# A change to a kernel

A Trainium2 kernel in raw Bass. Each change is traced through the code before it is run; then its result is given, and at the end why.

## The inputs

From the reference program:

~~~python
D_MODEL = 1024
BATCH = 1
SEQ = 256
DEPTH = 1
N_ATTN_HEADS = 8
SUB_HEAD_DIM = 64
V_HEAD_DIM = 2 * SUB_HEAD_DIM
ATTN_WIDTH = N_ATTN_HEADS * V_HEAD_DIM
ROPE_THETA = 10000.0
Q_BLOCK = 128
LAMBDA_BASE = 0.8
LAMBDA_AMP = 0.6
LAMBDA_RATE = 0.3
LRU_WIDTH = 1024
LRU_BLOCKS = 8
LRU_BLOCK_DIM = LRU_WIDTH // LRU_BLOCKS
CONV_WIDTH = 4
CONV_PAD_LEFT = (CONV_WIDTH - 1) // 2
CONV_PAD_RIGHT = CONV_WIDTH - 1 - CONV_PAD_LEFT
LRU_C = 8.0
N_DIRECTIONS = 2
N_GATED_BRANCHES = 2
PROJ_WIDTH = 3 * ATTN_WIDTH + 2 * LRU_WIDTH + N_GATED_BRANCHES * D_MODEL
SPLIT_POINTS = (ATTN_WIDTH, 2 * ATTN_WIDTH, 3 * ATTN_WIDTH,
                3 * ATTN_WIDTH + LRU_WIDTH, 3 * ATTN_WIDTH + 2 * LRU_WIDTH)
N_GROUPS = 4
EXPERTS_PER_GROUP = 4
N_EXPERTS = N_GROUPS * EXPERTS_PER_GROUP
TOP_K_IN_GROUP = 2
EXPERT_HIDDEN = 512
TOKEN_BLOCK = 128
RMS_EPS = 1e-6
DEPTH_2 = 2
HEAD_DIM = 64
N_HEADS = 4
BRANCH_WIDTH = N_HEADS * HEAD_DIM
N_BRANCHES = 4
MLA_Q_RANK = 192
MLA_V_DIM = 64
def setup_inputs(seed=0):
    out = dict(first_inputs(seed))
    for name, value in second_inputs(seed + 1).items():
        if name != "x":
            out[name + "_2"] = value
    return out
def setup_inputs(seed=0):
    import zlib
    import numpy as np
    out = dict(_drawn_inputs(seed))
    spreads = {}
    factors = {'q_norm_gain': 4.316,
     'k_norm_gain': 2.798,
     'lambda_k2': 5.161,
     'lru_ba': 8.0,
     'lru_bi': 5.261,
     'b_group_router': 4.428,
     'b_expert_router': 3.267,
     'mla_q_norm_2': 8.0,
     'mla_kv_norm_2': 8.0,
     'nsa_pos_2': 4.771,
     'nsa_b1_2': 8.0,
     'nsa_b2_2': 8.0,
     'b_merge_2': 8.0}
    for name, (base, spread) in spreads.items():
        noise = np.random.default_rng([zlib.crc32(name.encode()), seed]).standard_normal(out[name].shape)
        drawn = base * np.exp(spread * noise) if base else spread * noise
        out[name] = __import__('jax').numpy.asarray(drawn.astype(out[name].dtype))
    for name, factor in factors.items():
        out[name] = (out[name] * factor).astype(out[name].dtype)
    return out
~~~

## The kernel

This version passes the check below. Parts that the changes do not touch are left out, as marked.

~~~python
import math
from contextlib import ExitStack
import numpy as np
import concourse.bass as bass
from concourse import mybir
P = 128
SEQ = 256
NT = SEQ // P
D = 1024
NC = D // P
PROJ = 7168
HEADS = 8
# ... lines 13 to 15 left out
EXPERTS = 16
# ... lines 17 to 33 left out
DENSE, SPARSE = 3, 12
# ... lines 35 to 62 left out
    def done(self, instruction):
        instruction.then_inc(self.sem, 1)
        self.n += 1
        return instruction
    def wait(self):
        if self.n:
            self.eng.wait_ge(self.sem, self.n + self.base)
def two_blocks(nc, w, out, dbg=None):
    f32, f32r = mybir.dt.float32, mybir.dt.float32r
    ALU, ACT, AX = mybir.AluOpType, mybir.ActivationFunctionType, mybir.AxisListType
    ctx = ExitStack()
    with ctx:
# ... lines 75 to 84 left out
        mid_hi = sb("mid_high", [P, NC, SEQ], f32r)
        mid_lo = sb("mid_low", [P, NC, SEQ], f32r)
# ... lines 87 to 106 left out
        pairs = nc.dram_tensor("pairs", (2 * SEQ, D), f32, kind="Internal").ap()
# ... lines 108 to 135 left out
        block_free = [sem(f"block_free{p}") for p in range(2)]
# ... lines 137 to 195 left out
        hid_lo = sem("hidden_low")
# ... lines 197 to 218 left out
        def k_major(m, k0, c0, n=512):
            return m[k0:k0 + 512, c0:c0 + n].rearrange("(k p) n -> p k n", p=P)
        def matrix(m, order, n_last=512):
# ... lines 222 to 235 left out
        T_MOE = len(tiles)
# ... lines 237 to 256 left out
        def pair(g):
            return bank(2 * (g % 2), 2)
# ... lines 259 to 276 left out
        def low(dve, i, r=0):
            n = tiles[i][1]
            for part in range(2):
                cols = slice(2 * n * part, 2 * n * part + 2 * n)
                dve.wait_ge(hi_ready, halves_of(i, r) + part + 1)
                dve.tensor_tensor(lo_tile(i)[:, half_at(part, n)], raw_tile(i, n)[:, cols],
                                  hi_tile(i)[:, half_at(part, n)].bitcast(f32), ALU.subtract).then_inc(lo_ready, 1)
        def block_read(eng, g):
            eng.wait_ge(block_free[g % 2], g // 2 + 1)
# ... lines 286 to 298 left out
        def norm_act(act, k, half_ready):
# ... lines 300 to 302 left out
            nc.scalar.activation(xn[:, 0, :], x_tm[:, 0, :], ACT.Copy, scale=n_rs[:, 0:1]).then_inc(src_ready, 1)
# ... lines 304 to 349 left out
        def block_start(pe, g, rb=0):
            if g >= 2:
                pe.wait_ge(block_free[g % 2], g // 2 + rb)
# ... lines 353 to 389 left out
        def bc(a, shape):
            return a.unsqueeze(2).broadcast_to(shape)
# ... lines 392 to 476 left out
        def first_act(act):
# ... lines 478 to 484 left out
            def read_block(g):
                act.wait_ge(tile_used, halves_of(2 * g + 2))
                src = pair(g)
                if g < 2:
                    nc.scalar.activation(slot(0)[:, g * 1024:(g + 1) * 1024], src, ACT.Copy)\
                        .then_inc(block_free[g % 2], 1)
                elif g < 4:
                    nc.scalar.activation(slot(1)[:, (g - 2) * 1024:(g - 1) * 1024], src, ACT.Gelu_apprx_tanh)\
                        .then_inc(block_free[g % 2], 1)
                elif g < 10:
# ... lines 495 to 498 left out
                    nc.scalar.activation(dst[:, :, n:n + 512], src.rearrange("p (t n) -> p t n", t=NT), ACT.Copy)\
                        .then_inc(block_free[g % 2], 1)
                else:
# ... lines 502 to 507 left out
                    last.then_inc(block_free[g % 2], 1)
# ... lines 509 to 539 left out
            nc.scalar.activation(mid_hi[:, :, :], fm(5), ACT.Copy).then_inc(mid_hi_ready, 1)
# ... lines 541 to 571 left out
            for half in range(2):
                act.wait_ge(merged_ready, half + 1)
                cs4 = slice(4 * half, 4 * half + 4)
                nc.scalar.activation(mid_hi[:, cs4, :], merged[:, cs4, :], ACT.Copy).then_inc(mid_hi_ready, 1)
            for i in range(38, 41):
                high(act, i)
        def first_dve(dve):
# ... lines 579 to 682 left out
            for z, gain in enumerate(("qg", "kg")):
                g = prm(gain)
                for j, (tab, half) in enumerate((("cos", 0), ("sin", 1), ("sin", 0), ("cos", 1))):
                    own.done(dve.tensor_tensor(
                        rope_t[:, z, j, :, :], prm(tab).rearrange("p (t n) -> p t n", t=NT),
                        g[:, 32 * half:32 * half + 32].unsqueeze(1).broadcast_to([P, NT, 32]), ALU.mult))
            dve.wait_ge(lam_e, 1)
            own.done(dve.scalar_tensor_tensor(neg_lam, lam_x[:, 1:2], -LAM_INIT, lam_x[:, 0:1], ALU.add,
                                              ALU.subtract))
            dve.wait_ge(o_rt, 1)
            own.done(dve.reciprocal(rsq, ssq))
            for z in range(2):
                own.wait()
                xs = slot(4).rearrange("p (t h n) -> p t h n", t=NT, h=16)
                own.done(dve.tensor_tensor(slot(4).rearrange("p (m n) -> p m n", n=SUB),
                                           slot(10 + z).rearrange("p (m n) -> p m n", n=SUB),
                                           bc(rsq[:, 32 * z:32 * z + 32], [P, 32, SUB]), ALU.mult))
# ... lines 700 to 704 left out
                def table(j):
                    return rope_t[:, z, j, :, :].unsqueeze(2).broadcast_to([P, NT, 16, 32])
                for half, op in ((0, ALU.subtract), (1, ALU.add)):
# ... lines 708 to 720 left out
            def shift(g):
# ... lines 722 to 724 left out
                dve.tensor_reduce(a_nb, bank(4, 2).rearrange("p (s k) -> p s k", s=4), AX.X, ALU.max, negate=True)\
                    .then_inc(a_shift, 1)
            def output(g):
                hp, t = g // 2, g % 2
                dve.wait_ge(a_pv, g + 1)
                dve.tensor_tensor(o_tm[:, t, 2 * hp * VD:(2 * hp + 2) * VD].rearrange("p (h n) -> p h n", h=2),
                                  bank(7)[:, 0:2 * VD].rearrange("p (h n) -> p h n", h=2),
                                  bc(a_rs[:, 0:2], [P, 2, VD]), ALU.mult).then_inc(a_out, 1)
# ... lines 733 to 752 left out
            own.done(dve.tensor_reduce(ssq[:, 0:16], slot(7).rearrange("p (m n) -> p m n", n=VD), AX.X, ALU.add))
# ... lines 754 to 758 left out
            dve.tensor_tensor(slot(7).rearrange("p (m n) -> p m n", n=VD), slot(4).rearrange("p (m n) -> p m n", n=VD),
                              bc(rsq[:, 0:16], [P, 16, VD]), ALU.mult).then_inc(src_ready, 2)
# ... lines 761 to 765 left out
            for half in range(2):
                dve.wait_ge(mid_hi_ready, 2 + half)
                cs4 = slice(4 * half, 4 * half + 4)
                dve.tensor_tensor(mid_lo[:, cs4, :], merged[:, cs4, :], mid_hi[:, cs4, :].bitcast(f32), ALU.subtract)\
# ... lines 770 to 775 left out
        def gate_product(dve, g):
# ... lines 777 to 779 left out
            if g < 16:
                block_read(dve, 12 + g % 2)
                dve.tensor_tensor(m, pair(g), slot(9)[:, n:n + 1024], ALU.mult).then_inc(block_free[g % 2], 1)
            else:
                t = slot(7)[:, n:n + 1024]
                dve.tensor_tensor(t, pair(g), slot(8)[:, n:n + 1024], ALU.mult).then_inc(block_free[g % 2], 1)
                block_read(dve, g)
                dve.tensor_tensor(m, m, t, ALU.add).then_inc(merged_ready, 1)
        def add_block(dve, g, used, half):
            dve.wait_ge(tile_used, halves_of(used))
            xs = x_tm[:, :, 512 * half:512 * half + 512]
            dve.tensor_tensor(xs, xs, pair(g).rearrange("p (t n) -> p t n", t=NT), ALU.add)\
                .then_inc(block_free[g % 2], 1)
        M0, B0 = T_MOE, T_MOE // 2
        logits = slot(0)[:, 0:40].rearrange("p (t n) -> p t n", t=NT)
        silu_g, hid = slot(2)[:, 0:1024], slot(2)[:, 1024:2048]
        silu_s, hid_s = silu_g[:, 0:HIDDEN], hid[:, 0:HIDDEN]
        router_wh, router_wl = mid_hi[:, 7, 0:NC * 20], mid_lo[:, 7, 0:NC * 20]
        scratch_at = [64]
        def scratch(*dims):
            n = int(np.prod(dims))
            a = slot(0)[:, scratch_at[0]:scratch_at[0] + n]
            scratch_at[0] += n
            assert scratch_at[0] <= SLOT
            if len(dims) == 1:
                return a
            names = "abcd"[:len(dims)]
            return a.rearrange(f"p ({' '.join(names)}) -> p {' '.join(names)}", **dict(zip(names, dims)))
        g_dif, g_exp = scratch(2, 4), scratch(2, 4)
        e_dif, e_exp = scratch(2), scratch(2)
        w_top = [scratch(2), scratch(2)]
        cs = slot(1)[:, 0:NT * EXPERTS]
        cs_rank = slot(1)[:, 32:32 + NT * EXPERTS].rearrange("p (t r) -> p t r", t=NT)
        place_rank = slot(1)[:, 64:64 + NT * EXPERTS].rearrange("p (t r) -> p t r", t=NT)
        second_rank = slot(1)[:, 96:96 + NT * EXPERTS].rearrange("p (t r) -> p t r", t=NT)
        along, across = slot(1)[:, 128:256], slot(1)[:, 256:257]
        tie_row, row_of = slot(1)[:, 257:273], slot(1)[:, 273:275]
        below, ones = mid_hi[:, 6, 0:P], mid_hi[:, 6, P:2 * P]
        sel_r = mid_lo[:, 6, 0:NT * EXPERTS].rearrange("p (t e) -> p t e", t=NT)
        rows_r = mid_lo[:, 6, 32:32 + 2 * NT * EXPERTS].rearrange("p (t r z) -> p t r z", t=NT, z=2)
        one_hots = [m[:, 4:6, :] for m in (mid_hi, mid_lo)]
        y_stage = [tm(11)[:, b, :] for b in range(2)]
        PAIRS = SPARSE // 2
        def gate_at(i):
            return M0 + 6 if i == 0 else M0 + 4 + 6 * i
        def up_at(i):
            return gate_at(i) + 2
# ... lines 827 to 844 stand in the diff
        def item_tile(pe, i, out, k0, a_hi, a_lo, cols, first, final):
            for k in range(4):
                half_ready(pe, i, k)
                for q, (a, b) in enumerate(passes(a_hi, a_lo, i)):
# ... lines 849 to 851 left out
        def gather_chunk(pe, q, c):
# ... lines 853 to 866 left out
            if c == 3:
                for j in range(2):
                    for t in range(NT):
                        last = pe.matmul(bank(7)[:, 64 + 4 * q + 2 * j:66 + 4 * q + 2 * j],
                                         one_hots[q % 2][:, t, j * P:(j + 1) * P], rows_r[:, t, DENSE + 2 * q + j, :],
                                         start=(t == 0), stop=(t == 1))
                last.then_inc(place_mm, 1)
        def count_places(pe):
            pe.wait_ge(chosen, 1)
            at = bank(7)
            pe.matmul(at[:, 0:16], below, sel_r[:, 0, :], start=True, stop=False)
            pe.matmul(at[:, 0:16], ones, sel_r[:, 1, :], start=False, stop=True)
            pe.matmul(at[:, 16:32], below, sel_r[:, 1, :], start=True, stop=True)
            pe.matmul(at[:, 32:48], ones, sel_r[:, 0, :], start=True, stop=False)
            pe.matmul(at[:, 32:48], ones, sel_r[:, 1, :], start=False, stop=True).then_inc(counted, 1)
# ... lines 882 to 888 left out
        def item_down(pe, i):
            pe.wait_ge(s_lo, i + 1)
            for n in range(2):
                if i:
                    pe.wait_ge(s_out, 2 * i - 1 + n)
                else:
# ... lines 895 to 900 stand in the diff
            pe.wait_ge(turned_lo, 12)
            pe.wait_ge(router_split, 2)
            for t in range(NT):
                for k in range(NC):
                    for q, (a, b) in enumerate(((act_hi, router_wh), (act_hi, router_wl), (act_lo, router_wh))):
                        last = pe.matmul(bank(4)[:, t * 20:t * 20 + 20], a[:, k, t * P:(t + 1) * P],
                                         b[:, k * 20:(k + 1) * 20], start=(k == 0 and q == 0),
# ... lines 908 to 915 stand in the diff
            for c in range(2):
                gather_chunk(pe, 0, c)
            down_tile(pe, D_DOWN[0] + 1, DB_DOWN[0] + 1)
            for c in range(2, 4):
                gather_chunk(pe, 0, c)
            for i in range(SPARSE):
# ... lines 922 to 925 left out
                if i == 0:
                    pe.wait_ge(block_free[0], DB_DOWN[0] // 2 + 1)
# ... lines 928 to 947 left out
            for d in range(1, DENSE + 1):
                if d == 1:
                    pe.wait_ge(s_silu, SPARSE)
                    pe.wait_ge(s_hid, SPARSE)
                feature_tile(pe, D_GATE[d], DB_GATE[d], 0, act_hi, act_lo)
                if d == 1:
                    turn_hidden(pe, SPARSE - 1)
                feature_tile(pe, D_GATE[d] + 1, DB_GATE[d], 1, act_hi, act_lo)
# ... lines 956 to 970 stand in the diff
            elif M0 + n + 3 == T_LAYERS:
                pass
        def dense_silu(act, d):
            g = DB_GATE[d]
            act.wait_ge(tile_used, halves_of(D_GATE[d] + 2))
            if d == 1:
                act.wait_ge(s_hid, SPARSE)
            elif d:
                act.wait_ge(hid_lo, d)
            nc.scalar.activation(silu_g, pair(g), ACT.Silu).then_inc(block_free[g % 2], 1)
# ... lines 981 to 987 stand in the diff
            act.wait_ge(gathered, n + 1)
            for f in range(2):
                last = nc.scalar.activation(picked[q % 2][0][:, 2 * c + f, :], bank(5 + n % 2)[:, f * SEQ:(f + 1) * SEQ],
                                            ACT.Copy, scale=G2(2 * c + f))
# ... lines 992 to 997 left out
        def item_high(act, i):
            act.wait_ge(s_turn, i + 1)
            if i:
                act.wait_ge(tile_used, halves_of(down_at(i - 1) + 2))
            nc.scalar.activation(mid_hi[:, 0:4, 0:P], bank(4).rearrange("p (k t) -> p k t", k=4), ACT.Copy)\
                .then_inc(s_hi, 1)
        def item_out(act, i, n):
            act.wait_ge(tile_used, halves_of(down_at(i) + n + 1))
            if i >= 2 and n == 0:
                act.wait_ge(scattered[i % 2], 16 * (i // 2))
            nc.scalar.activation(y_stage[i % 2][:, 512 * n:512 * n + 512], bank(2 + n), ACT.Copy).then_inc(s_out, 1)
        def moe_act(act):
            def half_of_x(half):
                if half:
                    high(act, M0 + 1)
                block_read(act, 18 + half)
            norm_act(act, 1, half_of_x)
            nc.scalar.activation(router_wh, prm("router_w"), ACT.Copy).then_inc(router_split, 1)
            turn_act(act, 2, act_hi, G2)
            high(act, M0 + 2)
# ... lines 1018 to 1023 stand in the diff
                    nc.scalar.activation(g_exp, g_dif, ACT.Exp).then_inc(route_exp, 1)
                if n == 1:
                    dense_silu(act, 0)
# ... lines 1027 to 1034 stand in the diff
                if n == 5:
                    pick_high(act, 2)
                    pick_high(act, 3)
            for i in range(SPARSE):
                q, more = i // 2, i % 2 == 0 and i // 2 + 1 < PAIRS
                for n in range(6 if i else 4):
                    feed_moe(act, high, gate_at(i) - M0 + n)
# ... lines 1042 to 1049 left out
            for d in range(1, DENSE + 1):
                for n in range(6):
                    feed_moe(act, high, D_GATE[d] - M0 + n)
                    if d == 1 and n == 0:
                        item_high(act, SPARSE - 1)
                    if n == 1:
# ... lines 1056 to 1062 stand in the diff
            dve.wait_ge(tile_used, halves_of(D_UP[d] + 2))
            dve.wait_ge(block_free[g_gate % 2], g_gate // 2 + 1)
            if d == 1:
# ... lines 1066 to 1073 stand in the diff
            dve.wait_ge(block_free[before % 2], before // 2 + 1)
            for t in range(NT):
                xs = x_tm[:, t, 512 * n:512 * n + 512]
                c = cs[:, t * EXPERTS:t * EXPERTS + 1] if d == 0 else cs_rank[:, t, d - 1:d]
                last = dve.scalar_tensor_tensor(xs, pair(g)[:, t * 512:(t + 1) * 512], c, xs, ALU.mult, ALU.add)
            last.then_inc(block_free[g % 2], 1)
        def first_match(dve, own, values, best, out4):
            tie, top = scratch(2, 4), scratch(2)
            own.done(dve.tensor_tensor(tie, values, bc(best, [P, NT, 4]), ALU.is_equal))
            own.wait()
            own.done(dve.tensor_tensor(tie, tie, prm("first").unsqueeze(1).broadcast_to([P, NT, 4]), ALU.mult))
            own.wait()
            own.done(dve.tensor_reduce(top, tie, AX.X, ALU.max))
# ... lines 1087 to 1094 stand in the diff
            own.wait()
            gl = logits[:, :, 0:4]
            own.done(dve.tensor_reduce(g_max, gl, AX.X, ALU.max))
            own.wait()
            dve.tensor_tensor(g_dif, gl, bc(g_max, [P, NT, 4]), ALU.subtract).then_inc(route_exp, 1)
            first_match(dve, own, gl, g_max, g_one)
            mix, es = scratch(2, 4, 4), scratch(2, 4)
            own.done(dve.tensor_tensor(mix, logits[:, :, 4:20].rearrange("p t (g e) -> p t e g", g=4),
                                       g_one.unsqueeze(2).broadcast_to([P, NT, 4, 4]), ALU.mult))
            own.wait()
            own.done(dve.tensor_reduce(es, mix, AX.X, ALU.add))
            own.wait()
            m1, m2, one1, one2, es2 = scratch(2), scratch(2), scratch(2, 4), scratch(2, 4), scratch(2, 4)
# ... lines 1108 to 1114 stand in the diff
            own.wait()
            dve.wait_ge(route_exp, 2)
            dve.tensor_tensor(e_dif, m2, m1, ALU.subtract).then_inc(route_exp, 1)
            first_match(dve, own, es2, m2, one2)
            either, second = scratch(2, 4), scratch(2, 4, 4)
            own.done(dve.tensor_tensor(either, one1, one2, ALU.add))
            own.wait()
            own.done(dve.tensor_tensor(sel_r.rearrange("p t (g e) -> p t g e", g=4), bc3(g_one),
# ... lines 1123 to 1129 stand in the diff
            own.wait()
            dve.wait_ge(route_exp, 4)
            w1, w2 = w_top
            own.done(dve.scalar_tensor_tensor(w1, e_exp, 1.0, g_sum, ALU.add, ALU.mult))
            own.wait()
# ... lines 1135 to 1137 left out
            own.done(dve.tensor_tensor(cw, one1, bc(w1, [P, NT, 4]), ALU.mult))
            own.wait()
            own.done(dve.tensor_tensor(cw2, one2, bc(w2, [P, NT, 4]), ALU.mult))
            own.wait()
            own.done(dve.tensor_tensor(cw, cw, cw2, ALU.add))
            own.wait()
# ... lines 1144 to 1153 stand in the diff
            table, is_rank = scratch(E, E), scratch(E, E)
            wide = scratch(2, E, E)
            dve.wait_ge(counted, 1)
            own.done(dve.scalar_tensor_tensor(key, bank(7)[:, 32:48], float(E), tie_row, ALU.mult, ALU.add))
            own.done(dve.scalar_tensor_tensor(place, bank(7)[:, 0:32].rearrange("p (t e) -> p t e", t=NT), 1.0,
                                              sel_r.bitcast(f32), ALU.add, ALU.mult))
            own.wait()
            own.done(dve.tensor_tensor(table, key.unsqueeze(1).broadcast_to(square),
                                       key.unsqueeze(2).broadcast_to(square), ALU.is_gt))
            own.done(dve.tensor_scalar(place, place, -1.0, None, ALU.add))
            own.wait()
            own.done(dve.tensor_reduce(rank, table, AX.X, ALU.add))
            own.wait()
            own.done(dve.tensor_tensor(is_rank, along[:, 0:E].unsqueeze(2).broadcast_to(square),
                                       rank.unsqueeze(1).broadcast_to(square), ALU.is_equal))
            own.wait()
            own.done(dve.tensor_tensor(table, is_rank, along[:, 0:E].unsqueeze(1).broadcast_to(square), ALU.mult))
            own.wait()
# ... lines 1172 to 1191 stand in the diff
            for t in range(NT):
                for j in range(2):
                    r = DENSE + 2 * q + j
                    last = dve.tensor_scalar(one_hots[q % 2][:, t, j * P:(j + 1) * P], along, place_rank[:, t, r:r + 1],
                                             None, ALU.is_equal)
            last.then_inc(one_hot, 1)
        def pick_low(dve, n):
            q, c = n // 4, n % 4
            dve.wait_ge(picked_hi, n + 1)
            for f in range(2):
                k = 2 * c + f
                last = dve.scalar_tensor_tensor(picked[q % 2][1][:, k, :], bank(5 + n % 2)[:, f * SEQ:(f + 1) * SEQ],
                                                G2(k), picked[q % 2][0][:, k, :].bitcast(f32), ALU.mult, ALU.subtract)
            last.then_inc(picked_lo, 1)
        def pair_places(dve, own, q):
            sums, at = scratch(4), scratch(2)
# ... lines 1208 to 1220 left out
        def item_low(dve, i):
            dve.wait_ge(s_hi, i + 1)
            dve.tensor_tensor(mid_lo[:, 0:4, 0:P], bank(4).rearrange("p (k t) -> p k t", k=4),
                              mid_hi[:, 0:4, 0:P].bitcast(f32), ALU.subtract).then_inc(s_lo, 1)
# ... lines 1225 to 1231 left out
        def moe_dve(dve, own):
            norm_dve(dve, 1)
            dve.wait_ge(router_split, 1)
            dve.tensor_tensor(router_wl, prm("router_w"), router_wh.bitcast(f32), ALU.subtract)\
                .then_inc(router_split, 1)
            turn_dve(dve, 2, act_hi, act_lo, G2, lambda: low(dve, M0 + 1))
# ... lines 1238 to 1240 left out
            low(dve, M0 + 2)
            dve.wait_ge(xn_split, 1)
            dve.tensor_tensor(xn_lo, xn, xn_hi.bitcast(f32), ALU.subtract).then_inc(xn_split, 1)
            at = [M0 + 3]
            def between(n):
# ... lines 1246 to 1257 stand in the diff
            dense_add(dve, 0, 0, B0 - 2)
            low(dve, M0 + 8)
            pick_low(dve, 2)
            pick_low(dve, 3)
            dense_add(dve, 0, 1, B0 - 1)
            pair_places(dve, own, 0)
            for i in range(SPARSE):
                q, more = i // 2, i % 2 == 0 and i // 2 + 1 < PAIRS
                for n in range(6 if i else 4):
                    feed_moe(dve, low, gate_at(i) - M0 + n)
# ... lines 1268 to 1271 left out
                    if n == 2 and i % 2 and q + 2 < PAIRS:
                        pick_tokens(dve, q + 2)
                    if n == 3:
                        item_hidden(dve, i)
                        if more:
                            pair_places(dve, own, q + 1)
            for d in range(1, DENSE + 1):
                for n in range(6):
# ... lines 1280 to 1294 stand in the diff
        def expert_source(m, e, k0, c0):
            return m[bass.ds(e, 1)][:, k0:k0 + 512, c0:c0 + 512].rearrange("o (k p) n -> p (o k) n", p=P)
        def moe_sp(sp):
            wg, wu, wd = (w[n][0] for n in ("w_expert_gate", "w_expert_up", "w_expert_down"))
# ... lines 1299 to 1301 left out
            def down(at, e):
                for h in range(2):
                    load_tile(sp, at + h, 0, (expert_source(wd, e, 0, 512 * h), 512))
            gate_up(wg, D_GATE[0], 0)
            gate_up(wu, D_UP[0], 0)
            down(D_DOWN[0], 0)
            sp.wait_ge(ordered, 1)
            def expert(r):
                return sp.value_load(order_i[0:1, r:r + 1], min_val=0, max_val=EXPERTS - 1)
            before = None
            for i in range(SPARSE):
                e = expert(DENSE + i)
                gate_up(wg, gate_at(i), e)
                gate_up(wu, up_at(i), e)
                if i:
                    down(down_at(i - 1), before)
                before = e
# ... lines 1319 to 1326 stand in the diff
            pool.memset(slot(6)[:, 0:1024], 0.0).then_inc(pairs_clear, 1)
            pool.wait_ge(pairs_clear, 1)
            for n in range(4):
                pool.dma_start(pairs[n * P:(n + 1) * P, :], slot(6)[:, 0:1024]).then_inc(zeroed, 16)
        def moe_pool(pool):
# ... lines 1332 to 1334 left out
            pool.iota(row_of, [[2 * P, NT]], base=0, channel_multiplier=2, allow_small_or_imprecise_dtypes=True)
            pool.iota(tie_row, [[-1, EXPERTS]], base=EXPERTS - 1, channel_multiplier=0,
                      allow_small_or_imprecise_dtypes=True).then_inc(counting, 1)
            pool.wait_ge(counting, 1)
            pool.memset(tie_row[:, 0:1], -2.0 * EXPERTS * SEQ).then_inc(counting, 1)
            pool.wait_ge(zeroed, 64)
            for i in range(SPARSE):
# ... lines 1342 to 1346 left out
            for b in range(2):
                pool.wait_ge(scattered[b], 16 * (SPARSE // 2))
# ... lines 1349 to 1379 left out
        blk_hi, blk_lo = (m[:, 0:4, :].rearrange("p c t -> p (c t)") for m in (mid_hi, mid_lo))
# ... lines 1381 to 1404 left out
        def layer_pe(pe, l):
# ... lines 1406 to 1423 left out
            def prepare(kind):
                if kind in ("A", "D"):
                    q, kk, n = (AQ, AK, 0) if kind == "A" else (DQ, DK, 1)
                    if kind == "A":
                        pe.wait_ge(turned_lo, k * 4 + 4)
                        pe.wait_ge(block_free[BB % 2], BB // 2 + 1 + rb)
# ... lines 1430 to 1435 left out
                    if kind == "A":
                        for i in range(EARLY_A, W_GATE):
                            projection(i)
                        for g in (6, 7):
                            pe.wait_ge(block_free[(BB + g) % 2], (BB + g) // 2 + 1 + rb)
                    pe.wait_ge(prep_act, n + 1 + l * 13)
                    pe.wait_ge(prep_dve, n + 1 + l * 9)
                elif kind == "B":
# ... lines 1444 to 1571 left out
        def layer_act(act, l):
# ... lines 1573 to 1577 left out
            def feed_gate(n):
                feed(gate_tile(n))
                if n % 2:
# ... lines 1581 to 1586 left out
                    last.then_inc(block_free[g % 2], 1)
            high(act, TB, r)
            def half_of_x(half):
                if half:
                    high(act, TB + 1, r)
                act.wait_ge(block_free[half], (BB - 2) // 2 + 1 + rb)
# ... lines 1593 to 1602 left out
            for i in range(W_GATE):
# ... lines 1604 to 1606 left out
                if i == 10:
                    for g in (3, 4):
                        act.wait_ge(block_free[(BB + g) % 2], (BB + g) // 2 + 1 + rb)
# ... lines 1610 to 1613 left out
                if i % 2:
# ... lines 1615 to 1618 left out
                    nc.scalar.activation(proj[:, :, 512 * g:512 * g + n], src, ACT.Copy)\
                        .then_inc(block_free[(BB + g) % 2], 1)
            act.nop().then_inc(block_free[(BB + 7) % 2], 1)
            def prepare(kind):
                if kind == "D":
                    take_queries(kind, 2).then_inc(prep_act, 1)
                    g = BB + 6
                    act.wait_ge(block_free[g % 2], g // 2 + 1 + rb)
                    silu(DG).then_inc(gates_ready, 1)
                elif kind == "B":
# ... lines 1629 to 1648 left out
                    nc.scalar.activation(proj[:, :, 0:384], bank(6, 2).rearrange("p (t n) -> p t n", t=NT)[:, :, 0:384],
                                         ACT.Copy).then_inc(prep_act, 1)
# ... lines 1651 to 1653 left out
                    nc.scalar.activation(y_tm[:, :, 512:768].rearrange("p t (h n) -> p t h n", h=4),
                                         kv[:, :, :, MN:MN + HD], ACT.Copy).then_inc(prep_act, 1)
                    feed_gate(5)
                    take_queries(kind, 5).then_inc(prep_act, 1)
                elif kind == "cmp":
                    take_queries(kind, 6, 5)
                    nc.scalar.activation(kTs[0:HD, 0:2, :], bank(7)[0:HD, :].rearrange("p (h t) -> p h t", h=2),
                                         ACT.Copy).then_inc(prep_act, 1)
                    act.wait_ge(prep_dve, 7 + l * 9)
                    nc.scalar.activation(blk_hi, slot(11)[:, 1024:2048], ACT.Copy).then_inc(prep_act, 1)
# ... lines 1664 to 1678 left out
            for g, (kind, t) in enumerate(GROUPS_L):
# ... lines 1680 to 1699 left out
                for rd in range(ROUNDS[g]):
# ... lines 1701 to 1704 left out
                    nc.scalar.activation(pTs[0:keys, :], bank(6)[0:keys, :], ACT.Copy).then_inc(l_copied, 1)
# ... lines 1706 to 1709 left out
            for half in range(2):
                act.wait_ge(merged_ready, 2 * l + 3 + half)
                cs4 = slice(4 * half, 4 * half + 4)
                nc.scalar.activation(act_hi[:, cs4, :], fm(0)[:, cs4, :], ACT.Copy).then_inc(mid_hi_ready, 1)
# ... lines 1714 to 1719 left out
        def layer_dve(dve, l):
# ... lines 1721 to 1811 left out
            def arguments(g, kind, t):
# ... lines 1813 to 1845 left out
                if kind != "cmp":
                    dve.tensor_reduce(l_nb, p, AX.X, ALU.max, negate=True).then_inc(l_shift, 1)
# ... lines 1848 to 1866 left out
            def output(g, kind, t, factor):
# ... lines 1868 to 1880 left out
                elif kind == "cmp":
                    dve.tensor_tensor(y4, o4, bc(factor, [P, 4, HD]), ALU.mult).then_inc(l_out, 1)
# ... lines 1883 to 1914 left out
            for half in range(2):
                g = BB + B_BRANCH - 2 + half
                dve.wait_ge(block_free[g % 2], g // 2 + 1 + rb)
            for br in range(4):
                for half in range(2):
# ... lines 1920 to 1928 left out
                    dve.tensor_tensor(part if br else m, pair(g), gate, ALU.mult).then_inc(block_free[g % 2], 1)
                    if br == 3:
                        dve.wait_ge(block_free[g % 2], g // 2 + 1 + rb)
# ... lines 1932 to 1943 left out
            for half in range(2):
# ... lines 1945 to 1947 left out
                dve.tensor_tensor(xs, xs, pair(g).rearrange("p (t n) -> p t n", t=NT), ALU.add)\
                    .then_inc(block_free[g % 2], 1)
# ... lines 1950 to 1953 left out
        def layer_pool(pool, l):
            rb = l * (L_BLOCKS // 2)
            for br in (1, 2):
                for half in range(2):
                    g = BB + B_BRANCH + 2 * br + half
                    m, part = merged_half(half)
                    pool.wait_ge(block_free[g % 2], g // 2 + 1 + rb)
# ... lines 1961 to 2014 left out
        def _(pool):
# ... lines 2016 to 2023 left out
            with pool.Fori(0, LAYERS) as l:
                for g in (BB - 2, BB - 1):
                    pool.wait_ge(block_free[g % 2], g // 2 + 1 + l * (L_BLOCKS // 2))
# ... lines 2027 to 2137 left out
    arrays.update(params=pack(inputs), masks=masks(), cmp_masks=cmp_masks(),
                  final_gain=np.tile(np.asarray(inputs["final_norm_g_2"]).reshape(1, -1), (P, 1)))
# ... lines 2140 to 2145 left out
~~~

## The check

Each version is built for the chip and then run in the instruction-level simulator with its race detector on. The run must end, and the outputs must be finite and agree with the reference within bounds. A version can fail by a data race, a semaphore race, a deadlock, NaN or inf, wrong values, a read of memory that it has not written, or a refusal by the build. The simulator fills memory that was never written with NaN and refuses most reads of bytes that still belong to an earlier tile.

## Change 1, to the kernel above

~~~diff
--- before.py
+++ after.py
@@ -827,18 +827,20 @@
         def down_at(i):
             return M0 + 14 + 6 * i if i < SPARSE - 1 else M0 + 78
         D_GATE = [M0, M0 + 76, M0 + 82, M0 + 88]
-        D_UP = [M0 + 2, M0 + 80, M0 + 86, M0 + 92]
-        D_DOWN = [M0 + 4, M0 + 84, M0 + 90, M0 + 94]
+        D_UP = [M0 + 2, M0 + 80, M0 + 86, M0 + 90]
+        D_DOWN = [M0 + 4, M0 + 84, M0 + 92, M0 + 94]
         DB_GATE = [B0, B0 + 4, B0 + 6, B0 + 10]
-        DB_UP = [B0 + 1, B0 + 5, B0 + 9, B0 + 13]
-        DB_DOWN = [B0 + 2, B0 + 7, B0 + 11, B0 + 14]
-        def down_tile(pe, i, g):
+        DB_UP = [B0 + 1, B0 + 5, B0 + 9, B0 + 11]
+        DB_DOWN = [B0 + 2, B0 + 7, B0 + 12, B0 + 14]
+        def hidden_at(d):
+            return 4 if d == DENSE else 0
+        def down_tile(pe, i, g, c0=0):
             block_start(pe, g)
             for k in range(4):
                 half_ready(pe, i, k)
                 for t in range(NT):
                     for q, (a, b) in enumerate(passes(mid_hi, mid_lo, i)):
-                        last = pe.matmul(pair(g)[:, t * 512:(t + 1) * 512], a[:, k, t * P:(t + 1) * P],
+                        last = pe.matmul(pair(g)[:, t * 512:(t + 1) * 512], a[:, c0 + k, t * P:(t + 1) * P],
                                          b[:, k * 512:(k + 1) * 512], start=(k == 0 and q == 0),
                                          stop=(k == 3 and q == 2))
                 half_used(last, k)
@@ -895,6 +897,10 @@
                     pe.wait_ge(block_free[1], DB_DOWN[0] // 2 + 1)
                 item_tile(pe, down_at(i) + n, bank(2 + n), 0, mid_hi, mid_lo, slice(0, P), True, True)
         def moe_pe(pe):
+            def dense_down(d):
+                pe.wait_ge(hid_lo, d + 1)
+                for n in range(2):
+                    down_tile(pe, D_DOWN[d] + n, DB_DOWN[d] + n, hidden_at(d))
             turn_pe(pe, 2, xn)
             pe.wait_ge(turned_lo, 10)
             feature_tile(pe, M0, B0, 0, act_hi, act_lo)
@@ -908,8 +914,8 @@
                                          stop=(k == NC - 1 and q == 2))
             last.then_inc(router_mm, 1)
             feature_tile(pe, M0 + 1, B0, 1, act_hi, act_lo)
+            count_places(pe)
             feature_tile(pe, M0 + 2, B0 + 1, 0, act_hi, act_lo)
-            count_places(pe)
             feature_tile(pe, M0 + 3, B0 + 1, 1, act_hi, act_lo)
             pe.wait_ge(hid_lo, 1)
             down_tile(pe, D_DOWN[0], DB_DOWN[0])
@@ -956,15 +962,12 @@
                 if d == 1:
                     item_down(pe, SPARSE - 1)
                     pe.wait_ge(s_out, 2 * SPARSE)
-                else:
-                    pe.wait_ge(hid_lo, d)
-                    for n in range(2):
-                        down_tile(pe, D_DOWN[d - 1] + n, DB_DOWN[d - 1] + n)
+                elif d < DENSE:
+                    dense_down(d - 1)
                 for h in range(2):
                     feature_tile(pe, D_UP[d] + h, DB_UP[d], h, act_hi, act_lo)
-            pe.wait_ge(hid_lo, DENSE + 1)
-            for n in range(2):
-                down_tile(pe, D_DOWN[DENSE] + n, DB_DOWN[DENSE] + n)
+            for d in (DENSE - 1, DENSE):
+                dense_down(d)
         def feed_moe(eng, convert, n):
             if M0 + n + 3 < T_LAYERS:
                 convert(eng, M0 + n + 3)
@@ -981,7 +984,8 @@
         def dense_high(act, d):
             g = DB_UP[d]
             act.wait_ge(block_free[g % 2], g // 2 + 1)
-            nc.scalar.activation(mid_hi[:, 0:4, :], hid.rearrange("p (k t) -> p k t", k=4), ACT.Copy)\
+            c0 = hidden_at(d)
+            nc.scalar.activation(mid_hi[:, c0:c0 + 4, :], hid.rearrange("p (k t) -> p k t", k=4), ACT.Copy)\
                 .then_inc(hid_hi, 1)
         def pick_high(act, n):
             q, c = n // 4, n % 4
@@ -1018,6 +1022,8 @@
             act.wait_ge(src_ready, 6)
             nc.scalar.activation(xn_hi, xn, ACT.Copy).then_inc(xn_split, 1)
             for n in range(6):
+                if n == 3:
+                    dense_high(act, 0)
                 feed_moe(act, high, n)
                 if n == 0:
                     act.wait_ge(route_exp, 1)
@@ -1027,8 +1033,6 @@
                 if n == 2:
                     act.wait_ge(route_exp, 3)
                     nc.scalar.activation(e_exp, e_dif, ACT.Exp).then_inc(route_exp, 1)
-                if n == 3:
-                    dense_high(act, 0)
                 if n == 4:
                     pick_high(act, 0)
                     pick_high(act, 1)
@@ -1056,7 +1060,7 @@
                         dense_silu(act, d)
                     if d == 1 and n in (2, 3):
                         item_out(act, SPARSE - 1, n - 2)
-                    if n == 5:
+                    if n == (3 if d == DENSE else 5):
                         dense_high(act, d)
         def dense_hidden(dve, d):
             g, g_gate = DB_UP[d], DB_GATE[d]
@@ -1066,8 +1070,9 @@
                 dve.wait_ge(s_turn, SPARSE)
             dve.tensor_tensor(hid, pair(g), silu_g, ALU.mult).then_inc(block_free[g % 2], 1)
             dve.wait_ge(hid_hi, d + 1)
-            dve.tensor_tensor(mid_lo[:, 0:4, :], hid.rearrange("p (k t) -> p k t", k=4),
-                              mid_hi[:, 0:4, :].bitcast(f32), ALU.subtract).then_inc(hid_lo, 1)
+            c0 = hidden_at(d)
+            dve.tensor_tensor(mid_lo[:, c0:c0 + 4, :], hid.rearrange("p (k t) -> p k t", k=4),
+                              mid_hi[:, c0:c0 + 4, :].bitcast(f32), ALU.subtract).then_inc(hid_lo, 1)
         def dense_add(dve, d, n, before):
             g = DB_DOWN[d] + n
             dve.wait_ge(tile_used, halves_of(D_DOWN[d] + n + 1))
@@ -1087,8 +1092,8 @@
             own.wait()
             own.done(dve.tensor_tensor(out4, tie, bc(top, [P, NT, 4]), ALU.is_equal))
             own.wait()
-        def route(dve, own, between):
-            g_max, g_one, g_sum = scratch(2), scratch(2, 4), scratch(2)
+        def choose(dve, own):
+            g_max, g_one = scratch(2), scratch(2, 4)
             dve.wait_ge(router_mm, 1)
             own.done(dve.tensor_tensor(logits, bank(4)[:, 0:40].rearrange("p (t n) -> p t n", t=NT),
                                        prm("router_b").unsqueeze(1).broadcast_to([P, NT, 20]), ALU.add))
@@ -1108,7 +1113,6 @@
             own.done(dve.tensor_reduce(m1, es, AX.X, ALU.max))
             own.wait()
             first_match(dve, own, es, m1, one1)
-            between(1)
             own.done(dve.scalar_tensor_tensor(es2, one1, NEG, es, ALU.mult, ALU.add))
             own.wait()
             own.done(dve.tensor_reduce(m2, es2, AX.X, ALU.max))
@@ -1123,7 +1127,9 @@
                                        either.unsqueeze(2).broadcast_to([P, NT, 4, 4]), ALU.mult))
             own.wait()
             dve.nop().then_inc(chosen, 1)
-            between(1)
+            return g_one, one1, one2, second
+        def weigh(dve, own, g_one, one1, one2, second):
+            g_sum = scratch(2)
             own.done(dve.tensor_tensor(second, bc3(g_one), one2.unsqueeze(2).broadcast_to([P, NT, 4, 4]), ALU.mult))
             own.done(dve.tensor_reduce(g_sum, g_exp, AX.X, ALU.add))
             cw, cw2 = scratch(2, 4), scratch(2, 4)
@@ -1144,10 +1150,9 @@
             own.done(dve.tensor_tensor(cs.rearrange("p (t g e) -> p t g e", t=NT, g=4), bc3(g_one),
                                        cw.unsqueeze(2).broadcast_to([P, NT, 4, 4]), ALU.mult))
             own.wait()
-            return second
         def bc3(a):
             return a.unsqueeze(3).broadcast_to([P, NT, 4, 4])
-        def order_experts(dve, own, second):
+        def order_experts(dve, own):
             E = EXPERTS
             square = [P, E, E]
             place, key, rank, order = scratch(2, E), scratch(E), scratch(E), scratch(E)
@@ -1172,20 +1177,19 @@
             own.done(dve.tensor_reduce(order, table, AX.X, ALU.add))
             own.wait()
             dve.tensor_copy(order_i[:, :], order).then_inc(ordered, 1)
-            def by_rank(out, values):
-                own.done(dve.tensor_tensor(wide, is_rank.unsqueeze(1).broadcast_to([P, NT, E, E]),
-                                           values.unsqueeze(2).broadcast_to([P, NT, E, E]), ALU.mult))
-                own.wait()
-                own.done(dve.tensor_reduce(out, wide, AX.X, ALU.add))
-                own.wait()
-            by_rank(place_rank, place)
-            pick_tokens(dve, 0)
-            by_rank(second_rank, second.rearrange("p t g e -> p t (g e)"))
-            own.done(dve.tensor_tensor(rows_r[:, :, :, 0], second_rank, bc(row_of, [P, NT, E]), ALU.add))
+            return place, is_rank, wide
+        def by_rank(dve, own, is_rank, wide, out, values):
+            E = EXPERTS
+            own.done(dve.tensor_tensor(wide, is_rank.unsqueeze(1).broadcast_to([P, NT, E, E]),
+                                       values.unsqueeze(2).broadcast_to([P, NT, E, E]), ALU.mult))
+            own.wait()
+            own.done(dve.tensor_reduce(out, wide, AX.X, ALU.add))
+            own.wait()
+        def pair_rows_of(dve, own, is_rank, wide, second):
+            by_rank(dve, own, is_rank, wide, second_rank, second.rearrange("p t g e -> p t (g e)"))
+            own.done(dve.tensor_tensor(rows_r[:, :, :, 0], second_rank, bc(row_of, [P, NT, EXPERTS]), ALU.add))
             own.done(dve.tensor_scalar(rows_r[:, :, :, 1], second_rank, 0.0, 1.0, ALU.mult, ALU.add))
             own.wait()
-            pick_tokens(dve, 1)
-            by_rank(cs_rank, cs.rearrange("p (t e) -> p t e", t=NT))
         def pick_tokens(dve, q):
             if q >= 2:
                 dve.wait_ge(place_mm, q - 1)
@@ -1246,12 +1250,20 @@
                 for _ in range(n):
                     low(dve, at[0])
                     at[0] += 1
-            second = route(dve, own, between)
+            g_one, one1, one2, second = choose(dve, own)
             between(1)
-            order_experts(dve, own, second)
+            place, is_rank, wide = order_experts(dve, own)
+            between(1)
+            by_rank(dve, own, is_rank, wide, place_rank, place)
+            pick_tokens(dve, 0)
+            between(1)
+            pair_rows_of(dve, own, is_rank, wide, second)
             assert at[0] == M0 + 6, at
+            dense_hidden(dve, 0)
             low(dve, M0 + 6)
-            dense_hidden(dve, 0)
+            weigh(dve, own, g_one, one1, one2, second)
+            pick_tokens(dve, 1)
+            by_rank(dve, own, is_rank, wide, cs_rank, cs.rearrange("p (t e) -> p t e", t=NT))
             low(dve, M0 + 7)
             pick_low(dve, 0)
             pick_low(dve, 1)
@@ -1280,15 +1292,14 @@
                     feed_moe(dve, low, D_GATE[d] - M0 + n)
                     if d == 1 and n == 0:
                         item_low(dve, SPARSE - 1)
-                    if d > 1 and n in (2, 3):
-                        if (d, n) == (2, 2):
-                            dense_add(dve, 1, 0, DB_DOWN[0])
-                        else:
-                            dense_add(dve, d - 1, n - 2, DB_DOWN[d - 1] + n - 3 if n == 3 else DB_DOWN[d - 2] + 1)
-                    if d == DENSE and n == 4:
-                        dve.wait_ge(block_free[(DB_DOWN[d - 1] + 1) % 2], (DB_DOWN[d - 1] + 1) // 2 + 1)
+                    if d == 2 and n in (2, 3):
+                        dense_add(dve, 1, n - 2, DB_DOWN[1] if n == 3 else DB_DOWN[0] + 1)
+                    if d == DENSE and n == 0:
+                        dve.wait_ge(block_free[(DB_DOWN[1] + 1) % 2], (DB_DOWN[1] + 1) // 2 + 1)
                         add_pairs(dve, own)
-                    if n == 5:
+                    if d == DENSE and n in (4, 5):
+                        dense_add(dve, d - 1, n - 4, DB_DOWN[d - 1] if n == 5 else DB_DOWN[1] + 1)
+                    if n == (3 if d == DENSE else 5):
                         dense_hidden(dve, d)
             for n in range(2):
                 dense_add(dve, DENSE, n, DB_DOWN[DENSE - 1] + n)
@@ -1319,8 +1330,11 @@
             for d in range(1, DENSE + 1):
                 e = expert(d - 1)
                 gate_up(wg, D_GATE[d], e)
-                down(down_at(SPARSE - 1) if d == 1 else D_DOWN[d - 1], before)
+                if d < DENSE:
+                    down(down_at(SPARSE - 1) if d == 1 else D_DOWN[d - 1], before)
                 gate_up(wu, D_UP[d], e)
+                if d == DENSE:
+                    down(D_DOWN[d - 1], before)
                 before = e
             down(D_DOWN[DENSE], before)
         def clear_pairs(pool):
~~~

### Trace

1. Hunks in order.
 - Tables: `D_UP[3]` becomes M0+90, `D_DOWN[2]` M0+92, `DB_UP[3]` B0+11, `DB_DOWN[2]` B0+12. `hidden_at(3)` is 4, and `down_tile` gains `c0`.
 - PE: `dense_down` is new, `count_places` moves ahead of tile M0+2, and the last two downs run together.
 - ACT: `dense_high` uses `c0`. `dense_high(0)` comes before the feed at n=3, and `dense_high(3)` moves to n=3.
 - DVE: `dense_hidden` writes `mid_lo[:, c0:c0+4]`.
 - DVE routing: `route` splits into `choose` and `weigh`. `order_experts` loses its tail to `by_rank` and `pair_rows_of`. `moe_dve` calls them in a new order, and `dense_hidden(0)` moves before `low(M0+6)`.
 - DVE end: `add_pairs` moves to d=3 n=0, and the `dense_add` calls change places and `before` arguments.
 - SP: for d=3 the up load precedes the down load.

2. Tile and block order at the end. For d=3, PE uses gate tiles 88, 89 (block B0+10), up 90, 91 (B0+11), down of d=2 92, 93 (B0+12, B0+13), then down of d=3 94, 95 (B0+14, B0+15). SP issues gate, up, `down(D_DOWN[2])`, then `down(D_DOWN[3])`. The `before` expert at d=3 is still that of d=2 when its down load is issued. All tables agree.

3. Can the end deadlock? At d=3 the feeds convert tiles 91, 92, 93, 94 at n=0..3. `dense_hidden(3)` at n=3 needs tile 91 used, and that tile was converted at n=0. It also needs B0+10 freed, which `dense_silu` does at n=1. ACT's `dense_high(3)` needs B0+11 freed by DVE's first multiply, which precedes DVE's wait on `hid_hi`. PE's B0+12 needs B0+10 freed, and B0+13 needs B0+11 freed. `dense_add(2, 0)` at n=4 needs tile 92 used, which does not depend on it. The chain moves forward on the printed lines.

4. Does `mid_hi[:, 4:8]` for d=3 overwrite live one-hots, `below`, `ones` or router weights? ACT waits for `block_free` of B0+11. DVE signals that after `halves_of(D_UP[3] + 2)`, so PE is past every gather and count. `mid_lo[:, 4:8]` is written by DVE after the same wait. PE reads both after `hid_lo` reaches 4. Chunks 0:4 still hold d=2, so its delayed down reads the right data. The layers' uses of chunks 4 to 7 lie partly in omitted lines, and nothing printed conflicts.

5. The adds. `dense_add(1,0)` waits on B0+3 and `dense_add(1,1)` on B0+7. `add_pairs` waits on B0+8, `dense_add(2,0)` also on B0+8, and `dense_add(2,1)` on B0+12. Between `add_pairs` and `dense_add(2,0)` stands `dense_hidden(3)`. Its `hid_hi` wait depends on ACT, which depends on a DVE multiply issued after `add_pairs`; the Trainium skill's VectorE page says one intervening DVE op also removes the stale read. The body of `add_pairs` and the pool's load are left out. The printed scatter waits are met after `item_out(11)` at d=1, before d=3.

6. Front end. PE's `count_places` waits for `chosen`. `choose` needs `router_mm` and `route_exp` 2; ACT gives the latter at n=0. DVE then makes it 3, and ACT's n=2 makes it 4, which `weigh` awaits. Tiles M0, M0+1 and M0+2 are converted before `choose`. The three `between(1)` calls take `at` from M0+3 to M0+6, so the assert holds. ACT's `dense_high(0)` before `high(M0+6)` needs `dense_hidden(0)`, which DVE now issues before `low(M0+6)`. No cycle appears.

7. Is `rows_r` ready when PE uses it in `gather_chunk(0, 3)`? `pair_rows_of` precedes `dense_hidden(0)`, and PE waits `hid_lo` 1 before the gathers. The ordering holds; what the tile contains is a separate matter.

8. Who writes each value passed between the new functions?
 - `g_one`, `one1` and `one2` are written in `choose`.
 - `place`, `is_rank` and `wide` come from `order_experts`.
 - `cs` is written by `weigh`, before `by_rank(... cs_rank ...)`.
 - `second` is allocated in `choose` by `either, second = scratch(2, 4), scratch(2, 4, 4)`. The lines after it write `either`, write `sel_r`, wait, and execute `dve.nop().then_inc(chosen, 1)`, then return. None writes `second`.
 - Its only writer is the first instruction of `weigh`: `own.done(dve.tensor_tensor(second, bc3(g_one), one2..., ALU.mult))`.

9. When does the read come? In `moe_dve` the order is `choose`, `order_experts`, `by_rank(place_rank)`, `pick_tokens(0)`, `pair_rows_of(..., second)`, `dense_hidden(0)`, `low(M0 + 6)`, `weigh(...)`. `pair_rows_of` multiplies `is_rank` by `second` and reduces into `second_rank`. Then `rows_r[:, :, :, 0] = second_rank + row_of` is formed. The old code wrote `second` in `route`, before `order_experts` read it. Now the read precedes the write on one queue, on every schedule. `second_rank` and `rows_r` are not computed again after `weigh`.

10. What bytes are read? `second` lies in `slot(0)` past column 64. `read_block(0)` and `read_block(1)` filled all 2048 columns of `slot(0)` with ordinary activations. So the bytes have been written, and stale finite fp32 values are the expected content. The slot is one raw allocation viewed by slices, so there is no printed tile handover to refuse.

11. Consequence. `row_of` is 2·token, and `second` should add 1 for the second-choice expert. With stale values the row is 2t plus an arbitrary number. Small values round to 2t for both experts of a token, so one output overwrites the other and row 2t+1 keeps its zero. Larger values send outputs to another token's rows or beyond the 512 rows. The matmul in `gather_chunk(c == 3)` carries these rows to the scatter indices, and `add_pairs` sums the wrong rows. An out-of-range index or two colliding scatters in flight is possible, depending on the stale numbers and on omitted scatter lines.

12. Weighing. The sequencing of blocks, tiles and semaphores closes. The read of `second` before `weigh` writes it is certain. It creates no unordered access by itself, since the write follows the read behind the `own.wait()` calls in `by_rank`. Finite stale contents point first to misplaced expert rows and wrong values. An index outside `pairs` or a collision between scatters ranks behind, as it depends on the data.

Verdict before the run: it gives wrong values (chance of passing: 4 in 100).

### Result

The version failed with a data race.

~~~text
RaceCondition: Single-core race (core 0)
WRITE(pairs) without proper synchronization with prior op WRITE(pairs) that updates scattered0 to 32, but this WRITE only waited on scattered0 >= 16. Both are SDMA packets (numbered per (queue, engine) ring, over the whole run, in the order their producers registered them): prior is packet #7 on SWDGE queue 0 (qPoolDynamic) engine 1; current is packet #8 on SWDGE queue 0 (qPoolDynamic) engine 1: same ring (engine 1), but no packet from #7 up to (not including) #8 carries DMB or WB, and a bit on the later packet itself orders nothing before it. Remedy: DMB or WB on the earlier packet (or one be [cut]
Prior Instruction I-1002 :  PL DMACopy out=[dt.float32@pairs_set:[[1024, 512], [1, 1024]]] in=[dt.float32@arena_set+22528:[[24576, 128], [1, 1024]], dt.int32@pair_places_set+2:[[12, 128], [1, 1]], R[Pool_val_511_1000]] queue=qPoolDynamic mode=Copy oob_is_err=False cce_op=AluOpType.bypass single_packet=False ant_dge_precooked=False  update:S[scattered0]+=16
Current Instruction I-1007 :  PL DMACopy out=[dt.float32@pairs_set:[[1024, 512], [1, 1024]]] in=[dt.float32@arena_set+23552:[[24576, 128], [1, 1024]], dt.int32@pair_places_set+3:[[12, 128], [1, 1]], R[Pool_val_511_1005]] queue=qPoolDynamic mode=Copy oob_is_err=False cce_op=AluOpType.bypass single_packet=False ant_dge_precooked=False  update:S[scattered1]+=16
~~~

## Trying a fix

Steps 8 and 9 found the fault, and step 11 its collision. I-1002 and I-1007 scatter from `pair_places` columns 2 and 3; colliding rows in `pairs` need more than `scattered0` >= 16. The repair must write `second` before `pair_rows_of`; `choose` already has both sources. The remedy is cut.

~~~diff
--- before.py
+++ after.py
@@ -1128,8 +1128,8 @@
             own.wait()
             dve.nop().then_inc(chosen, 1)
+            own.done(dve.tensor_tensor(second, bc3(g_one), one2.unsqueeze(2).broadcast_to([P, NT, 4, 4]), ALU.mult))
             return g_one, one1, one2, second
         def weigh(dve, own, g_one, one1, one2, second):
             g_sum = scratch(2)
-            own.done(dve.tensor_tensor(second, bc3(g_one), one2.unsqueeze(2).broadcast_to([P, NT, 4, 4]), ALU.mult))
             own.done(dve.tensor_reduce(g_sum, g_exp, AX.X, ALU.add))
             cw, cw2 = scratch(2, 4), scratch(2, 4)
~~~

`second` is now formed after `one2` is complete, and the `own.wait()` calls in `order_experts` cover it before `pair_rows_of` reads it. Each token's two rows become 2t and 2t+1, so different scatters name different rows. Scratch space and the count of own increments do not grow. The race stopped the run near the fourth scatter, so a fault in the reordered end, around `add_pairs` or chunks 4 to 7, could still show; the printed waits there close. Chance of passing: 86 in 100.

The patched version passed the check.

The run confirms that the race is gone and that the reordered end passes; the patched version was not run on a chip. The patch cures the fault by restoring the write before its reader. It gives up no part of the change beyond the place of that one line. `weigh` keeps a parameter `second` that it no longer uses. That different scatters then name different rows also rests on left-out lines of `pair_places`.

## Why change 1 failed

A value must be written before its reader in the same queue's program. Before the change `route` did this: it formed `second` and returned it to `order_experts`. Correct values give each token rows 2t and 2t+1, and those distinct rows, rather than a wait, kept consecutive scatters apart in `pairs`. That stale values made two of them share a row is likely, since the message names none; the pass after moving one write bears it out.

A chip would be harmed: by the code, the wrong places arise on every schedule. The DMA page of the Trainium skill says that the same engine or queue does not order two DMAs, and that the completion semaphore is the ordering an author has.

The trace in hindsight. Steps 8 and 9 reached the cause, and the patched version bears them out. The wrong forecast comes from steps 11 and 12. Step 11 named "two colliding scatters in flight" but left it as merely possible, and step 12 ranked it behind wrong values. Neither step asked which check would fire first. The run checks races as it goes, so an overlap between scatters in flight stops it before any output is compared. Step 11's own row numbers pointed there: on printed evidence the disjoint rows 2t and 2t+1 are all that separates consecutive scatters, and stale numbers remove that. The printed `item_out` wait, `scattered[i % 2]` at `16 * (i // 2)`, guards the staging buffer of the same parity and does not cover the scatter just before.

Step 5 cites an intervening DVE op as removing a stale read. The page measured that, but it also says that a same-engine read-after-write is treated as needing a semaphore, so it is weak support.

To carry over. When a split function moves the writer of a value past its reader and that value becomes a scatter index, check whether distinct indices were what kept scatters in flight apart; if so, a race can be reported before any wrong value is compared.
